# A change to a kernel

A Trainium2 kernel in Tile for eight cores. Each change is traced through the code before it is run; then its result is given, and at the end why.

## The inputs

From the reference program:

~~~python
D_MODEL = 1024
BATCH = 1
SEQ = 256
DEPTH = 2
CHUNK = 64
RMS_EPS = 1e-6
CONV_WIDTH = D_MODEL // 2
SHORT_CONV_K = 3
SB_HEADS = 8
SB_HEAD_DIM = 64
SB_WIDTH = SB_HEADS * SB_HEAD_DIM
Q_BLOCK = 128
EVEN_PROJ = 3 * CONV_WIDTH + 3 * SB_WIDTH
EVEN_MIX = CONV_WIDTH + SB_WIDTH
D_INNER = 2 * D_MODEL
SSM_HEAD_DIM = 64
SSM_HEADS = D_INNER // SSM_HEAD_DIM
SSM_GROUPS = 8
SSM_HPG = SSM_HEADS // SSM_GROUPS
SSM_STATE = 128
SSM_CONV_K = 4
SSM_CONV_DIM = D_INNER + 2 * SSM_GROUPS * SSM_STATE
ODD_PROJ = D_INNER + SSM_CONV_DIM + SSM_HEADS
N_EXPERT_GROUPS = 4
EXPERTS_PER_GROUP = 8
N_EXPERTS = N_EXPERT_GROUPS * EXPERTS_PER_GROUP
TOP_K_EXPERT = 2
EXPERT_FF = 512
MOE_BLOCK = 256
kernel_name = 'hybrid_conv_stickbreak_ssd_hmoe'
~~~

The reference program's inputs, by name, type and shape, before any split over the cores:

~~~text
x: bfloat16 [1, 256, 1024]
even_w_in: bfloat16 [1, 1024, 3072]
even_conv_w: bfloat16 [1, 3, 512]
even_w_out: bfloat16 [1, 1024, 1024]
odd_in_proj: bfloat16 [1, 1024, 6176]
odd_conv_w: bfloat16 [1, 4, 4096]
odd_conv_b: bfloat16 [1, 4096]
odd_dt_bias: bfloat16 [1, 32]
odd_a_log: bfloat16 [1, 32]
odd_d_skip: bfloat16 [1, 32]
odd_norm_w: bfloat16 [1, 2048]
odd_out_proj: bfloat16 [1, 2048, 1024]
norm_mix: bfloat16 [2, 1024]
norm_ffn: bfloat16 [2, 1024]
router_g_w: bfloat16 [2, 1024, 4]
router_g_b: bfloat16 [2, 4]
router_e_w: bfloat16 [2, 4, 1024, 8]
router_e_b: bfloat16 [2, 4, 8]
expert_w_gate: bfloat16 [2, 32, 1024, 512]
expert_w_up: bfloat16 [2, 32, 1024, 512]
expert_w_down: bfloat16 [2, 32, 512, 1024]
final_norm: bfloat16 [1024]
~~~

## The kernel

This version passes the check below. Parts that the changes do not touch are left out, as marked.

~~~python
# ... lines 1 to 5 stand in the diff
F32 = mybir.dt.float32
I32 = mybir.dt.int32
ALU = mybir.AluOpType
ACT = mybir.ActivationFunctionType
AX = mybir.AxisListType
ET = mybir.EngineType
D = 1024
EPS = 1e-6
# ... lines 14 to 37 stand in the diff
    out = outs[0]
    import contextlib
    es = contextlib.ExitStack()
    with es:
        cp = es.enter_context(tc.sbuf_pool(name="cp", bufs=1))
        wp = es.enter_context(tc.sbuf_pool(name="wp", bufs=4))
        wk = es.enter_context(tc.sbuf_pool(name="wk", bufs=1))
        sm = es.enter_context(tc.sbuf_pool(name="sm", bufs=2))
        pp = es.enter_context(tc.psum_pool(name="pp", bufs=6))
        pq = es.enter_context(tc.psum_pool(name="pq", bufs=2))
        es.enter_context(nc.allow_non_contiguous_dma("parameter vectors and column slices"))
        def ps():
            return pp.tile([128, 512], F32, name="ps", tag="ps")
        def psm():
            return pq.tile([128, 512], F32, name="pm", tag="pm")
        S.preload_act_table_set("natural_log_exp_and_others")
        x2 = ins["x"][0].rearrange("(j p) d -> p j d", p=128)
# ... lines 55 to 86 stand in the diff
            w, b = wr[l], rb[l]
            return [
                (w[:, 0:4], ins["router_g_w"][l][own, :]),
                (w[:, 4:36].rearrange("p (g e) -> p g e", g=4), ins["router_e_w"][l][:, own, :].rearrange("g p e -> p g e")),
# ... lines 91 to 112 stand in the diff
        def wdma(dst, src, gate=None):
            d = SY.dma_start(out=dst, in_=src)
            if gate is not None:
                tc.add_manual_dep(d.ins, gate.ins.name, SYNC, reason="weights behind the exchange")
        def alloc_experts():
            return [
                (
                    wp.tile([128, 8, 512], BF, name="wg", tag="wg"),
                    wp.tile([128, 8, 512], BF, name="wu", tag="wu"),
                    wp.tile([128, 4, D], BF, name="wd", tag="wd"),
                )
                for _ in range(4)
            ]
        def load_part(ew, l, g, which, half, gate=None):
            e = bass.ds(pid + g * 8, 1)
# ... lines 128 to 141 stand in the diff
                SY.dma_start(out=dst, in_=src)
        ipw = ins["odd_in_proj"][0].rearrange("(k p) c -> p k c", p=128)
        win1 = cp.tile([128, 8, 772], BF, name="win1")
        wout1 = cp.tile([128, 16, 128], BF, name="wout1")
        W1 = [(768, pid * 4 + 6144, 4), (0, pid * 128 + 4096, 128), (128, pid * 128 + 5120, 128), (256, pid * 256 + 2048, 256), (512, pid * 256, 256)]
        def load_win1(i, gate=None):
            dst, src, n = W1[i]
            wdma(win1[:, :, dst : dst + n], ipw[:, :, bass.ds(src, n)], gate)
        epsc = cp.tile([128, 1], F32, name="epsc")
# ... lines 151 to 158 stand in the diff
            S.activation(dst[:], lt[:], ACT.Exp, scale=-0.5)
# ... lines 160 to 181 stand in the diff
        pab = ps()
        pcv = ps()
        for k in range(8):
            T.matmul(pab[:, 0:256], lhsT=win0[:, k, 0:128], rhs=hnT[:, k, :], start=(k == 0), stop=(k == 7))
        for k in range(8):
            T.matmul(pab[:, 256:512], lhsT=win0[:, k, 128:256], rhs=hnT[:, k, :], start=(k == 0), stop=(k == 7))
        qT = wk.tile([128, 256], BF, name="qT")
        kT = wk.tile([128, 256], BF, name="kT")
        S.activation(qT[64:128, :], pab[64:128, 0:256], ACT.Copy, scale=0.125)
        V.tensor_copy(kT[64:128, :], pab[64:128, 256:512])
        gc = wk.tile([64, 256], F32, name="gc", tag="yd", bufs=2)
        S.copy(gc[:], pab[0:64, 0:256])
        upad = wk.tile([64, 258], F32, name="upad")
        V.memset(upad[:, 0:2], 0.0)
        V.tensor_tensor(upad[:, 2:258], pab[0:64, 256:512], gc[:], ALU.mult)
        for j in range(2):
            for k in range(8):
                T.matmul(pcv[:, 256 + j * 64 : 320 + j * 64], lhsT=hnT[:, k, j * 128 : (j + 1) * 128], rhs=win0[:, k, 320:384], start=(k == 0), stop=(k == 7))
        for k in range(8):
# ... lines 201 to 208 stand in the diff
        c2 = wk.tile([64, 256], F32, name="c2", tag="zr", bufs=2)
        V.scalar_tensor_tensor(c2[:], upad[:, 1:257], pf[0:64, 37:38], c1[:], ALU.mult, ALU.add)
        c3 = wk.tile([64, 256], F32, name="c3", tag="yd", bufs=2)
        V.scalar_tensor_tensor(c3[:], upad[:, 2:258], pf[0:64, 38:39], c2[:], ALU.mult, ALU.add)
        V.tensor_tensor(mix[0:64, :], pcv[0:64, 0:256], c3[:], ALU.mult)
        def zmm(dst, last):
            T.matmul(dst[:, 0:256], lhsT=kT[64:128, 0:128], rhs=qT[64:128, :], start=True, stop=last)
            T.matmul(dst[:, 256:384], lhsT=kT[64:128, 128:256], rhs=qT[64:128, 128:256], start=True, stop=last)
        pz = ps()
        zmm(pz, True)
        az = wk.tile([128, 384], F32, name="az", tag="el", bufs=2)
        S.activation(az[:], pz[:, 0:384], ACT.Abs)
        S.activation(az[:], az[:], ACT.Exp, scale=-1.0)
        S.activation(az[:], az[:], ACT.Ln, bias=1.0)
        sp = wk.tile([128, 3, 128], BF, name="sp", tag="mt", bufs=2)
        spf = sp[:].rearrange("p a b -> p (a b)")
        V.scalar_tensor_tensor(spf, pz[:, 0:384], 0.0, az[:], ALU.max, ALU.add)
        V.tensor_tensor(sp[:, 0::2, :], sp[:, 0::2, :], UTS.unsqueeze(1).to_broadcast([128, 2, 128]), ALU.mult)
        pz2 = ps()
        T.matmul(pz2[:, 0:256], lhsT=kT[64:128, 0:128], rhs=qT[64:128, :], start=True, stop=False)
        T.matmul(pz2[:, 0:128], lhsT=IDN, rhs=MNEG, start=False, stop=False)
        T.matmul(pz2[:, 0:256], lhsT=NLI, rhs=spf[:, 0:256], start=False, stop=False)
        T.matmul(pz2[:, 128:256], lhsT=NEG1, rhs=spf[:, 256:384], start=False, stop=True)
        T.matmul(pz2[:, 256:384], lhsT=kT[64:128, 128:256], rhs=qT[64:128, 128:256], start=True, stop=False)
        T.matmul(pz2[:, 256:384], lhsT=IDN, rhs=MNEG, start=False, stop=False)
        T.matmul(pz2[:, 256:384], lhsT=NLI, rhs=spf[:, 256:384], start=False, stop=True)
        att = wk.tile([128, 384], BF, name="att", tag="mt", bufs=2)
        S.activation(att[:], pz2[:, 0:384], ACT.Exp)
# ... lines 237 to 243 stand in the diff
                inc = cc.remote_dma_broadcast_einops(dst, src, remote_sem=r, repeat=pattern)
                cc.wait_inc(r, inc, acquire=[dst])
                return cc.last_trigger
        def gather2(d0, s0, d1, s1, p0="R p f -> S p R f", p1="R p f -> S p R f"):
            with tc.collective(replica_groups=GROUPS8, shared_outs=[d0, d1], sems=2) as cc:
                r0, r1 = cc.sems
                i0 = cc.remote_dma_broadcast_einops(d0, s0, remote_sem=r0, repeat=p0)
                i1 = cc.remote_dma_broadcast_einops(d1, s1, remote_sem=r1, repeat=p1)
                cc.wait_inc(r0, i0, acquire=[d0])
                cc.wait_inc(r1, i1, acquire=[d1])
                return cc.last_trigger
        def alltoall(dst, src):
            with tc.collective(replica_groups=GROUPS8, shared_outs=[dst], sems=1) as cc:
                (r,) = cc.sems
                inc = cc.remote_dma_broadcast_einops(dst, src, remote_sem=r, rearrange="R p S f -> S p R f")
                cc.wait_inc(r, inc, acquire=[dst])
                return cc.last_trigger
        pxr = pp.tile([128, 256], BF, name="pxr", tag="ps")
        for j in range(2):
# ... lines 263 to 279 stand in the diff
            V.tensor_scalar(hw[:], h[:], pf[:, wcol : wcol + 1], None, ALU.mult)
            sq = wk.tile([128, 256], BF, name="sq", tag="sq", bufs=2)
            S.activation(sq[:], h[:], ACT.Square)
            pl = psm()
            for j in range(2):
                js = slice(j * 128, (j + 1) * 128)
                T.matmul(pl[:, j * n : j * n + 1], lhsT=sq[:, js], rhs=ONES[:, 0:1], start=True, stop=True)
                if wrt is not None:
                    T.matmul(pl[:, j * n + 2 : j * n + 38], lhsT=hw[:, js], rhs=wrt[:], start=True, stop=True)
            lg = wk.tile([128, 2, n], F32, name="lg" + tag)
            V.memset(lg[:, :, 1:2], 0.0)
            plv = pl[:, 0 : 2 * n].rearrange("p (j c) -> p j c", j=2)
            V.tensor_copy(lg[:, :, 0:1], plv[:, :, 0:1])
            if wrt is not None:
                V.tensor_copy(lg[:, :, 2:38], plv[:, :, 2:38])
            lall = cp.tile([128, 8, 2 * n], F32, name="lall" + tag)
            pt = pq.tile([128, 2, 128], BF, name="ptx", tag="pm")
# ... lines 297 to 305 stand in the diff
            rstd_of(rs, L[:, :, 0])
            hnt = wk.tile([128, 2, 8, 128], BF, name="hnt", tag="B")
            hv = hall[:].rearrange("p r (j d) -> p j r d", j=2)
            if wrt is None:
                V.tensor_scalar(hnt[:, 0], hv[:, 0], rs[:, 0:1], None, ALU.mult)
            else:
                S.activation(hnt[:, 0], hv[:, 0], ACT.Copy, scale=rs[:, 0:1])
            S.activation(hnt[:, 1], hv[:, 1], ACT.Copy, scale=rs[:, 1:2])
            return L, rs, hnt, sent
# ... lines 315 to 320 stand in the diff
            gl = lt[:, :, 0:4]
            gm = sm.tile([128, 2, 1], F32, name="gm")
            V.tensor_reduce(gm[:], gl, axis=AX.X, op=ALU.max)
            dd = wk.tile([128, 2, 9], F32, name="dd", tag="dd")
            V.tensor_tensor(dd[:, :, 5:9], gl, gm[:].to_broadcast([128, 2, 4]), ALU.subtract)
            pen = sm.tile([128, 2, 4, 1], F32, name="pen")
            V.tensor_scalar(pen[:, :, :, 0], dd[:, :, 5:9], 0.0, -BIG, ALU.is_lt, ALU.mult)
            lm = wk.tile([128, 2, 4, 8], F32, name="lm", tag="lm")
            le = lt[:, :, 4:36].rearrange("p j (g e) -> p j g e", g=4)
            V.tensor_tensor(lm[:], le, pen[:].to_broadcast([128, 2, 4, 8]), ALU.add)
            m8 = sm.tile([128, 2, 8], F32, name="m8")
            for j in range(2):
                V.max(m8[:, j, :], lm[:, j].rearrange("p g e -> p (g e)"))
            lo = sm.tile([128, 2, 4], F32, name="lo")
            V.tensor_copy(lo[:], lm[:, :, :, bass.ds(pidv, 1)].rearrange("p j g o -> p j (g o)"))
            sel = sm.tile([128, 2, 4], BF, name="sel")
            V.tensor_tensor(sel[:], lo[:], m8[:, :, 1:2].to_broadcast([128, 2, 4]), ALU.is_ge)
            V.tensor_tensor(dd[:, :, 0:4], lo[:], m8[:, :, 0:1].to_broadcast([128, 2, 4]), ALU.subtract)
            V.tensor_tensor(dd[:, :, 4:5], m8[:, :, 1:2], m8[:, :, 0:1], ALU.subtract)
            ee = wk.tile([128, 2, 9], F32, name="ee", tag="ee")
            ei = S.activation(ee[:], dd[:], ACT.Exp)
            with tc.issue_after(ei.ins):
                S.preload_act_table_set(SILU_SET)
            pc = psm()
            T.matmul(pc[:, 0:4], lhsT=UTI, rhs=sel[:, 0, :], start=True, stop=True)
            T.matmul(pc[:, 4:8], lhsT=UTI, rhs=sel[:, 1, :], start=True, stop=False)
            T.matmul(pc[:, 4:8], lhsT=ONES, rhs=sel[:, 0, :], start=False, stop=True)
            T.matmul(pc[:, 8:12], lhsT=ONES, rhs=sel[:, 0, :], start=True, stop=False)
            T.matmul(pc[:, 8:12], lhsT=ONES, rhs=sel[:, 1, :], start=False, stop=True)
            p1 = wk.tile([128, 8, 1], F32, name="p1", tag="p1")
            V.tensor_tensor(p1[:, :, 0], pc[:, 0:8], sel[:].rearrange("p j g -> p (j g)"), ALU.mult)
            gs = sm.tile([128, 2], F32, name="gs")
            V.tensor_reduce(gs[:], ee[:, :, 5:9], axis=AX.X, op=ALU.add)
            den = sm.tile([128, 2], F32, name="den")
            V.scalar_tensor_tensor(den[:], ee[:, :, 4], 1.0, gs[:], ALU.add, ALU.mult)
            V.reciprocal(den[:], den[:])
            ga = sm.tile([128, 2, 4], F32, name="ga")
            V.tensor_tensor(ga[:], ee[:, :, 0:4], sel[:], ALU.mult)
            gsum = sm.tile([128, 2], F32, name="gsum")
            V.tensor_reduce(gsum[:], ga[:], axis=AX.X, op=ALU.add)
            gt = wk.tile([128, 2], BF, name="gt", tag="gt")
            V.tensor_tensor(gt[:], gsum[:], den[:], ALU.mult)
            ysb = wk.tile([128, 8, 256], BF, name="ysb" + tag, tag="Dd")
            def round_(rnd, first):
                oh = wk.tile([128, 2, 4, CAP], BF, name="oh", tag="oh")
                ohv = oh[:].rearrange("p j g c -> p (j g) c")
                if first:
                    pos = p1
                else:
                    pos = wk.tile([128, 8, 1], F32, name="posr", tag="posr")
                    V.tensor_scalar(pos[:], p1[:], float(-CAP * rnd), None, ALU.add)
                V.tensor_tensor(ohv, IOTA.unsqueeze(1).to_broadcast([128, 8, CAP]), pos[:].to_broadcast([128, 8, CAP]), ALU.is_equal)
                ohf = oh[:].rearrange("p j g c -> p j (g c)")
                xg = wk.tile([128, 8, 256], BF, name="xg", tag="A")
                for kk in range(4):
                    pg = ps()
                    for u in range(2):
                        k = kk * 2 + u
                        for j in range(2):
                            T.matmul(pg[:, u * 256 : (u + 1) * 256], lhsT=hnt[:, j, k, :], rhs=ohf[:, j, :], start=(j == 0), stop=(j == 1))
                    dst = xg[:, 2 * kk : 2 * kk + 2, :].rearrange("p k c -> p (k c)")
                    if kk % 2 == 0:
                        V.tensor_copy(dst, pg[:])
                    else:
                        S.copy(dst, pg[:])
                pt = pq.tile([128, 2, 256], BF, name="pst", tag="pm")
                for q in range(2):
                    for j in range(2):
                        T.transpose(pt[:, q, j * 128 : (j + 1) * 128], ohf[:, j, q * 128 : (q + 1) * 128], IDN)
                st = wk.tile([128, 2, 256], BF, name="st", tag="st")
                V.tensor_copy(st[:], pt[:])
                pgt = psm()
# ... lines 393 to 395 left out
                gsl = sm.tile([128, 2], F32, name="gsl")
                V.tensor_copy(gsl[:], pgt[:, 0:2])
                hb = wk.tile([128, 4, 4, CAP], BF, name="hb", tag="hb")
                osb = wk.tile([128, 2, D], BF, name="osb", tag="C")
                for q in range(2):
                    pos_ = [ps(), ps()]
                    for eo in range(2):
                        e = q * 2 + eo
                        wg, wu, wd = ew[e]
                        pgu = ps()
                        for side, w in ((0, wg), (1, wu)):
                            for m in range(4):
                                c0 = side * 256 + m * CAP
                                for k in range(8):
                                    T.matmul(pgu[:, c0 : c0 + CAP], lhsT=w[:, k, m * 128 : (m + 1) * 128], rhs=xg[:, k, e * CAP : (e + 1) * CAP], start=(k == 0), stop=(k == 7))
# ... lines 411 to 437 stand in the diff
            cmx = nc.values_load(cnt[0:1, 0:1], engines=[ET.PE, ET.DVE, ET.Activation], min_val=0, max_val=256)
            with tc.If(cmx > CAP) as cmp:
                for rnd in range(1, 256 // CAP):
                    round_(rnd, False)
# ... lines 442 to 454 stand in the diff
                for dst, src in late[(Q0 + i) * per : (Q0 + i + 1) * per]:
                    wdma(dst, src, gate)
            for i in range(3):
                load_win1(i, gate)
# ... lines 459 to 475 stand in the diff
        S.activation(sq1[:], h2[:], ACT.Square)
# ... lines 477 to 486 stand in the diff
            load_part(ew1, 1, *p_, sent)
        pb = psm()
        T.matmul(pb[:, 0:256], lhsT=onesf[:], rhs=ss8[:], start=True, stop=True)
        for j in range(2):
            T.matmul(pb[:, 256 + j : 257 + j], lhsT=ss8[:, j * 128 : (j + 1) * 128], rhs=onesf[:, 0:1], start=True, stop=True)
# ... lines 492 to 506 stand in the diff
                T.matmul(pdt[:, j * 4 : j * 4 + 4], lhsT=hwT[:, k, j * 128 : (j + 1) * 128], rhs=win1[:, k, 768:772], start=(k == 0), stop=(k == 7))
        dv = sm.tile([128, 2, 4], F32, name="dv")
        for j in range(2):
            V.scalar_tensor_tensor(dv[:, j, :], pdt[:, j * 4 : j * 4 + 4], rsall[:, 256 + j : 257 + j], hpf[:, 0:4], ALU.mult, ALU.add)
        da = sm.tile([128, 2, 4], F32, name="da")
        S.activation(da[:], dv[:], ACT.Abs)
        S.activation(da[:], da[:], ACT.Exp, scale=-1.0)
        S.activation(da[:], da[:], ACT.Ln, bias=1.0)
        dt = sm.tile([128, 2, 4, 1], F32, name="dt")
        V.scalar_tensor_tensor(dt[:, :, :, 0], dv[:], 0.0, da[:], ALU.max, ALU.add)
        dta = sm.tile([128, 2, 4], F32, name="dta")
        V.scalar_tensor_tensor(dta[:], dt[:, :, :, 0], -1.0, aneg[:].unsqueeze(1).to_broadcast([128, 2, 4]), ALU.mult, ALU.mult)
# ... lines 519 to 538 stand in the diff
        for hl in range(2):
            T.matmul(pcs[:, 4:8], lhsT=UTI, rhs=dhl[:, hl, 1, :], start=(hl == 0), stop=False)
# ... lines 541 to 563 stand in the diff
                o = hh * 256
                for hl in range(2):
                    bc = dhl[:, hl, 0, h_ : h_ + 1].to_broadcast([128, 128])
                    T.matmul(pbc[:, o : o + 128], lhsT=bc, rhs=UTI, start=(hl == 0), stop=(hl == 1))
                for hl in range(2):
                    bc0 = dhl[:, hl, 0, h_ : h_ + 1].to_broadcast([128, 128])
                    bc1 = dhl[:, hl, 1, h_ : h_ + 1].to_broadcast([128, 128])
                    T.matmul(pbc[:, o + 128 : o + 256], lhsT=bc0, rhs=ONES, start=(hl == 0), stop=False)
                    T.matmul(pbc[:, o + 128 : o + 256], lhsT=bc1, rhs=UTI, start=False, stop=(hl == 1))
            for hh in range(2):
                h_ = 2 * m + hh
                o = hh * 256
# ... lines 576 to 583 stand in the diff
                T.matmul(pyh[hh * 64 : hh * 64 + 64, 128:256], lhsT=xdt[:, 4 + h_, :], rhs=mt[:, 256:384], start=False, stop=True)
            yd = wk.tile([128, 256], F32, name="yd", tag="yd", bufs=2)
            V.scalar_tensor_tensor(yd[:], xbc[:, 2 + m, :], pf[:, 34 + m : 35 + m], pyh[:, 0:256], ALU.mult, ALU.add)
            V.tensor_tensor(yz[:, m, :], yd[:], zs[:, m, :], ALU.mult)
            V.tensor_tensor(ysq[:, m, :], yz[:, m, :], yz[:, m, :], ALU.mult)
        pn = ps()
        for m in range(2):
            T.matmul(pn[:, 0:256], lhsT=ONES, rhs=ysq[:, m, :], start=(m == 0), stop=(m == 1))
        rg = wk.tile([128, 256], F32, name="rg", tag="rsall")
# ... lines 593 to 603 stand in the diff
                i = 2 * r + m
                T.matmul(pw1[:, 0:256], lhsT=wout1[:, i, :], rhs=yall[:, r, m * 256 : (m + 1) * 256], start=(i == 0), stop=(i == 15))
        h3 = cp.tile([128, 256], F32, name="h3")
        V.tensor_tensor(h3[:], pw1[:, 0:256], h2[:], ALU.add)
        def stream1(gate):
            for p_ in parts[P2 + P3 :]:
                load_part(ew1, 1, *p_, gate)
        h4, _ = moe("b", 1, h3, 10, ew1, stream1)
        _, _, fin, _ = moe_send("c", h4, 11, None)
        o2 = out[0].rearrange("(j p) d -> p j d", p=128)
        SY.dma_start(out=o2[:, 0, :], in_=fin[:, 0].rearrange("p r d -> p (r d)"))
        S.dma_start(out=o2[:, 1, :], in_=fin[:, 1].rearrange("p r d -> p (r d)"))
~~~

## The check

Each version is built for the chip and then run in the instruction-level simulator with its race detector on. The run must end, and the outputs must be finite and agree with the reference within bounds. A version can fail by a data race, a semaphore race, a deadlock, NaN or inf, wrong values, a read of memory that it has not written, or a refusal by the build. The simulator fills memory that was never written with NaN and refuses most reads of bytes that still belong to an earlier tile. Tile gives a tile its slot at its first write; tiles of one tag take their slots in the order in which the code first writes them, while other ready work may be reordered; a deadlock over slots is found when the kernel is built. The race detector takes semaphore waits and drains, with what follows from them, as order. Queue order serves between TensorE's matmuls and transposes, except in the row-tile case below; on another engine it does not order a compute instruction's write after an earlier compute instruction's read, whatever the distance. It also counts as data races, when nothing orders them, two engines on one PSUM bank and 32-partition quadrant, reads included; two matmuls from different row tiles of one tiling mode into one bank and quadrant; and two Pool instructions in which different Q7 cores both read or both write the same 16 partitions, the cores being counted from each operand's start partition. A wait on an engine's compute instruction covers its earlier compute instructions. Most reads of SBUF or PSUM bytes last written under another tensor's name are refused, padding included.

## Change 1, to the kernel above

~~~diff
--- before.py
+++ after.py
@@ -1,5 +1,3 @@
-import numpy as np
-import ml_dtypes
 import concourse.bass as bass
 from concourse import mybir
 BF = mybir.dt.bfloat16
@@ -14,24 +12,11 @@
 CAP = 64
 GROUPS8 = [list(range(8))]
 BIG = 1.0e30
-Q0, Q1, P2, P3 = 5, 3, 14, 3
+Q0, Q1, P2, P3 = 5, 2, 11, 3
+W = (22, 10, 16, 8, 12)
 SILU_SET = "silu_and_others"
 def input_shard_spec():
     return {}
-def _const_blob():
-    p = np.arange(128)[:, None]
-    f = np.arange(128)[None, :]
-    parts = [
-        (p == f).astype(np.float32),
-        (p <= f).astype(np.float32),
-        (p < f).astype(np.float32),
-        -(p >= f).astype(np.float32),
-        -np.ones((128, 128), np.float32),
-        np.ones((128, 128), np.float32),
-        np.where(p < f, 0.0, -BIG).astype(np.float32),
-        np.broadcast_to(np.arange(1, CAP + 1, dtype=np.float32)[None, :], (128, CAP)),
-    ]
-    return np.concatenate(parts, axis=1).astype(ml_dtypes.bfloat16)
 def kernel(tc, ins, outs):
     nc = tc.nc
     V, S, G, T, SY = nc.vector, nc.scalar, nc.gpsimd, nc.tensor, nc.sync
@@ -55,32 +40,45 @@
         xt = wk.tile([128, 2, D], BF, name="xt", tag="A")
         SY.dma_start(out=xt[:, 0, :], in_=x2[:, 0, :])
         S.dma_start(out=xt[:, 1, :], in_=x2[:, 1, :])
-        blob = _const_blob()
-        cb_d = nc.inline_tensor(blob, name="cblob")
-        cb = cp.tile([128, blob.shape[1]], BF, name="cb")
-        S.dma_start(out=cb[:], in_=cb_d[:, :])
-        IDN, UTI, UTS = cb[:, 0:128], cb[:, 128:256], cb[:, 256:384]
-        NLI, NEG1, ONES, MNEG = cb[:, 384:512], cb[:, 512:640], cb[:, 640:768], cb[:, 768:896]
-        IOTA = cb[:, 896 : 896 + CAP]
-        pv = cp.tile([128, 40], BF, name="pv")
-        V.memset(pv[:], 0.0)
-        SY.dma_start(out=pv[:, 0:8], in_=ins["norm_mix"][0].rearrange("(k p) -> p k", p=128))
+        cb = cp.tile([128, 8, 128], BF, name="cb")
+        IDN, UTI, UTS, NLI, NEG1, ONES, MNEG = [cb[:, i, :] for i in range(7)]
+        IOTA = cb[:, 7, 0:CAP]
+        def select(dst, src, op, fill):
+            G.affine_select(out=dst, in_=src, compare_op=op, fill=fill, base=0, pattern=[[1, 128]], channel_multiplier=-1)
+        V.memset(ONES, 1.0)
+        V.memset(NEG1, -1.0)
+        zero = cp.tile([128, 256], BF, name="zero")
+        V.memset(zero[:], 0.0)
+        select(IDN, ONES, ALU.is_equal, 0.0)
+        select(UTI, ONES, ALU.is_ge, 0.0)
+        select(UTS, ONES, ALU.is_gt, 0.0)
+        V.tensor_scalar(NLI, UTS, -1.0, None, ALU.add)
+        V.tensor_scalar(MNEG, UTS, -1.0, BIG, ALU.add, ALU.mult)
+        G.iota(IOTA, pattern=[[1, CAP]], base=1, channel_multiplier=0, allow_small_or_imprecise_dtypes=True)
+        def warm(n):
+            w_ = psm()
+            for _ in range(n):
+                T.matmul(w_[:, 0:256], lhsT=zero[:, 0:128], rhs=zero[:], start=True, stop=True)
+        warm(W[0])
+        rowa = cp.tile([12, 128], BF, name="rowa")
+        V.memset(rowa[:], 0.0)
+        SY.dma_start(out=rowa[0:8, :], in_=ins["norm_mix"][0].rearrange("(k p) -> k p", p=128))
         pid = SY.partition_id()
         pidv = V.partition_id()
         win0 = cp.tile([128, 8, 384], BF, name="win0")
         w_in = ins["even_w_in"][0].rearrange("(k p) c -> p k c", p=128)
         for i, g in enumerate([1, 3, 2, 4, 0, 5]):
             SY.dma_start(out=win0[:, :, i * 64 : (i + 1) * 64], in_=w_in[:, :, bass.ds(pid * 64 + g * 512, 64)])
-        def col(ap1d, n=128):
-            return ap1d.rearrange("(p o) -> p o", o=1)
-        SY.dma_start(out=pv[0:64, 36:39], in_=ins["even_conv_w"][0][:, bass.ds(pid * 64, 64)].rearrange("k c -> c k"))
+        def row(ap1d):
+            return ap1d.rearrange("(o p) -> o p", o=1)
+        SY.dma_start(out=rowa[9:12, 0:64], in_=ins["even_conv_w"][0][:, bass.ds(pid * 64, 64)])
         own = bass.ds(pid * 128, 128)
         xsl = wk.tile([128, 2, 128], BF, name="xsl")
         SY.dma_start(out=xsl[:], in_=x2[:, :, own])
         wout0 = cp.tile([128, 8, 128], BF, name="wout0")
         SY.dma_start(out=wout0[0:64], in_=ins["even_w_out"][0][0:512, own].rearrange("(r p) c -> p r c", p=64))
         SY.dma_start(out=wout0[64:128], in_=ins["even_w_out"][0][512:1024, own].rearrange("(r p) c -> p r c", p=64))
-        SY.dma_start(out=pv[:, 8:9], in_=col(ins["norm_ffn"][0][own]))
+        SY.dma_start(out=rowa[8:9, :], in_=row(ins["norm_ffn"][0][own]))
         wr = [cp.tile([128, 36], BF, name=f"wr{l}") for l in range(2)]
         rb = [cp.tile([128, 36], BF, name=f"rb{l}") for l in range(2)]
         def router_loads(l):
@@ -91,22 +89,25 @@
                 (b[:, 0:4], ins["router_g_b"][l].partition_broadcast(128)),
                 (b[:, 4:36], ins["router_e_b"][l].flatten().partition_broadcast(128)),
             ]
-        pv2 = cp.tile([128, 28], BF, name="pv2")
+        rowb = cp.tile([25, 128], BF, name="rowb")
         hp = cp.tile([128, 12], BF, name="hp")
         four = bass.ds(pid * 4, 4)
+        cw, cbias = ins["odd_conv_w"][0], ins["odd_conv_b"][0]
         late = router_loads(0) + [
-            (pv2[:, 1:2], col(ins["norm_mix"][1][own])),
-            (pv2[:, 2:3], col(ins["norm_ffn"][1][own])),
-            (pv2[:, 3:4], col(ins["final_norm"][own])),
-        ]
-        for t, off in enumerate([pid * 128 + 2048, pid * 128 + 3072, pid * 256, pid * 256 + 128]):
-            late.append((pv2[:, 4 + 4 * t : 8 + 4 * t], ins["odd_conv_w"][0][:, bass.ds(off, 128)].rearrange("k c -> c k")))
-            late.append((pv2[:, 20 + t : 21 + t], col(ins["odd_conv_b"][0][bass.ds(off, 128)])))
-        late += [
-            (pv2[:, 24:26], ins["odd_norm_w"][0][bass.ds(pid * 256, 256)].rearrange("(m p) -> p m", p=128)),
             (hp[:, 0:4], ins["odd_dt_bias"][0][four].partition_broadcast(128)),
             (hp[:, 4:8], ins["odd_a_log"][0][four].partition_broadcast(128)),
             (hp[:, 8:12], ins["odd_d_skip"][0][four].partition_broadcast(128)),
+            (rowb[0:1, :], row(ins["norm_mix"][1][own])),
+            (rowb[1:2, :], row(ins["norm_ffn"][1][own])),
+            (rowb[2:3, :], row(ins["final_norm"][own])),
+        ]
+        for t, off in enumerate([pid * 128 + 2048, pid * 128 + 3072, pid * 256, pid * 256 + 128]):
+            late.append((rowb[3 + 4 * t : 7 + 4 * t, :], cw[:, bass.ds(off, 128)]))
+            if t < 2:
+                late.append((rowb[19 + t : 20 + t, :], row(cbias[bass.ds(off, 128)])))
+        late += [
+            (rowb[21:23, :], cbias[bass.ds(pid * 256, 256)].rearrange("(m p) -> m p", p=128)),
+            (rowb[23:25, :], ins["odd_norm_w"][0][bass.ds(pid * 256, 256)].rearrange("(m p) -> m p", p=128)),
         ] + router_loads(1)
         SYNC = mybir.DependencyInfo(mybir.DependencyClass.Sync, mybir.DependencyReason.DATA)
         NOSYNC = mybir.DependencyInfo(mybir.DependencyClass.NoSync, mybir.DependencyReason.DATA)
@@ -128,14 +129,14 @@
             t = ew[g][which]
             if which < 2:
                 src = ins[("expert_w_gate", "expert_w_up")[which]][l][e].rearrange("o (k p) f -> p (o k) f", p=128)
-                hs = slice(half * 4, half * 4 + 4)
+                sl = (slice(None), slice(half * 4, half * 4 + 4), slice(None))
             else:
                 src = ins["expert_w_down"][l][e].rearrange("o (m p) d -> p (o m) d", p=128)
-                hs = slice(half * 2, half * 2 + 2)
-            wdma(t[:, hs, :], src[:, hs, :], gate)
+                sl = (slice(None), slice(None), slice(half * 512, half * 512 + 512))
+            wdma(t[sl], src[sl], gate)
         parts = [(g, w, hf) for g in range(4) for w in range(3) for hf in range(2)]
         ew0 = alloc_experts()
-        per = 2
+        per = 4
         for i, p_ in enumerate(parts[0:Q0]):
             load_part(ew0, 0, *p_)
             for dst, src in late[i * per : (i + 1) * per]:
@@ -151,8 +152,7 @@
         V.memset(epsc[:], EPS)
         onesf = cp.tile([8, 128], F32, name="onesf")
         V.memset(onesf[:], 1.0)
-        pf0 = cp.tile([128, 8], F32, name="pf0")
-        V.tensor_copy(pf0[:], pv[:, 0:8])
+        pf = cp.tile([128, 40], F32, name="pf")
         def rstd_of(dst, src, n=D):
             lt = wk.tile(list(dst.shape), F32, name="lnv", tag=f"lnv{dst.shape[-1]}")
             S.activation(lt[:], src, ACT.Ln, bias=epsc[0 : dst.shape[0], :], scale=1.0 / n)
@@ -160,22 +160,27 @@
         ss0 = sm.tile([128, 2], F32, name="ss0")
         jk = wk.tile([128, 2, D], BF, name="jk", tag="C")
         S.activation(jk[:, 0, :], xt[:, 0, :], ACT.Square, accum_out=ss0[:, 0:1])
-        S.activation(jk[:, 1, :], xt[:, 1, :], ACT.Square, accum_out=ss0[:, 1:2])
-        rs0 = sm.tile([128, 2], F32, name="rs0")
-        rstd_of(rs0, ss0[:])
+        V.scalar_tensor_tensor(jk[:, 1, :], xt[:, 1, :], 1.0, xt[:, 1, :], ALU.mult, ALU.mult, accum_out=ss0[:, 1:2])
         hn = wk.tile([128, 2, D], BF, name="hn0", tag="B")
         for j in range(2):
-            V.tensor_scalar(hn[:, j, :], xt[:, j, :], rs0[:, j : j + 1], None, ALU.mult)
+            rs0 = sm.tile([128, 1], F32, name="rs0")
+            rstd_of(rs0, ss0[:, j : j + 1])
+            V.tensor_scalar(hn[:, j, :], xt[:, j, :], rs0[:], None, ALU.mult)
+        ppa = pq.tile([128, 16], BF, name="ppa", tag="pm")
+        T.transpose(ppa[:, 0:12], rowa[:], IDN[0:12, 0:12])
+        V.tensor_copy(pf[:, 0:9], ppa[:, 0:9])
+        V.tensor_copy(pf[:, 36:39], ppa[:, 9:12])
+        pf0 = pf
         hnT = wk.tile([128, 8, 256], BF, name="hnT0", tag="Dd")
         for half in range(2):
             pt = pp.tile([128, 4, 256], BF, name="pt", tag="ps")
-            for kk in range(4):
-                k = half * 4 + kk
-                for j in range(2):
+            for j in range(2):
+                for kk in range(4):
+                    k = half * 4 + kk
                     T.transpose(pt[:, kk, j * 128 : (j + 1) * 128], hn[:, j, k * 128 : (k + 1) * 128], IDN)
             for kk in range(4):
                 k = half * 4 + kk
-                if kk % 2 == 0:
+                if kk != 1:
                     V.tensor_scalar(hnT[:, k, :], pt[:, kk, :], pf0[:, k : k + 1], None, ALU.mult)
                 else:
                     S.activation(hnT[:, k, :], pt[:, kk, :], ACT.Copy, scale=pf0[:, k : k + 1])
@@ -201,8 +206,6 @@
             T.matmul(pcv[0:64, 0:256], lhsT=win0[:, k, 256:320], rhs=hnT[:, k, :], start=(k == 0), stop=(k == 7))
         vt = wk.tile([128, 2, 64], BF, name="vt")
         V.tensor_copy(vt[:], pcv[:, 256:384].rearrange("p (j c) -> p j c", j=2))
-        pf = cp.tile([128, 40], F32, name="pf")
-        V.tensor_copy(pf[:, 36:39], pv[:, 36:39])
         mix = wk.tile([128, 256], BF, name="mix")
         c1 = wk.tile([64, 256], F32, name="c1", tag="zr", bufs=2)
         V.tensor_scalar(c1[:], upad[:, 0:256], pf[0:64, 36:37], None, ALU.mult)
@@ -237,7 +240,7 @@
         po = ps()
         T.matmul(po[64:128, 0:256], lhsT=vt[:, 0, :], rhs=att[:, 0:256], start=True, stop=False)
         T.matmul(po[64:128, 128:256], lhsT=vt[:, 1, :], rhs=att[:, 256:384], start=False, stop=True)
-        S.copy(mix[64:128, :], po[64:128, 0:256])
+        mix_done = S.copy(mix[64:128, :], po[64:128, 0:256])
         def gather(dst, src, pattern="R p f -> S p R f"):
             with tc.collective(replica_groups=GROUPS8, shared_outs=[dst], sems=1) as cc:
                 (r,) = cc.sems
@@ -263,17 +266,18 @@
             T.transpose(pxr[:, j * 128 : (j + 1) * 128], xsl[:, j, :], IDN)
         h0 = cp.tile([128, 256], F32, name="h0")
         V.tensor_copy(h0[:], pxr[:])
-        V.tensor_copy(pf[:, 8:9], pv[:, 8:9])
         mall = cp.tile([128, 8, 256], BF, name="mall", tag="X0")
-        sent = gather(mall[:], mix[:])
+        gather(mall[:], mix[:])
+        warm(W[1])
         for p_ in parts[Q0 : Q0 + Q1]:
-            load_part(ew0, 0, *p_, sent)
+            load_part(ew0, 0, *p_, mix_done)
         pw = ps()
         for r in range(8):
             T.matmul(pw[:, 0:256], lhsT=wout0[:, r, :], rhs=mall[:, r, :], start=(r == 0), stop=(r == 7))
         h1 = cp.tile([128, 256], F32, name="h1")
         V.tensor_tensor(h1[:], pw[:, 0:256], h0[:], ALU.add)
         last_silu = [None]
+        ysb_last = [None]
         def moe_send(tag, h, wcol, wrt):
             n = 38 if wrt is not None else 2
             hw = wk.tile([128, 256], BF, name="hw", tag="hw", bufs=2)
@@ -297,9 +301,9 @@
             for j in range(2):
                 T.transpose(pt[:, j, :], hw[:, j * 128 : (j + 1) * 128], IDN)
             ht = wk.tile([128, 256], BF, name="ht" + tag)
-            V.tensor_copy(ht[:], pt[:].rearrange("p j c -> p (j c)"))
+            sent = V.tensor_copy(ht[:], pt[:].rearrange("p j c -> p (j c)"))
             hall = cp.tile([128, 8, 256], BF, name="hall" + tag, tag="X1")
-            sent = gather2(lall[:], lg[:].rearrange("p j c -> p (j c)"), hall[:], ht[:])
+            gather2(lall[:], lg[:].rearrange("p j c -> p (j c)"), hall[:], ht[:])
             L = wk.tile([128, 2, n], F32, name="L" + tag)
             V.tensor_reduce(L[:].rearrange("p j c -> p (j c)"), lall[:].rearrange("p r c -> p c r"), axis=AX.X, op=ALU.add)
             rs = wk.tile([128, 2], F32, name="rs" + tag)
@@ -315,6 +319,7 @@
         def moe(tag, l, h, wcol, ew, stream):
             L, rs, hnt, sent = moe_send(tag, h, wcol, wr[l])
             stream(sent)
+            warm(W[2])
             lt = wk.tile([128, 2, 36], F32, name="lt", tag="lt")
             for j in range(2):
                 V.scalar_tensor_tensor(lt[:, j, :], L[:, j, 2:38], rs[:, j : j + 1], rb[l][:], ALU.mult, ALU.add)
@@ -411,27 +416,32 @@
                         sg = wk.tile([128, 256], BF, name="sg", tag="sg", bufs=2)
                         last_silu[0] = S.activation(sg[:], pgu[:, 0:256], ACT.Silu)
                         V.tensor_tensor(hb[:, e].rearrange("p m c -> p (m c)"), pgu[:, 256:512], sg[:], ALU.mult)
-                    for eo in range(2):
-                        e = q * 2 + eo
-                        wd = ew[e][2]
-                        for nh in range(2):
+                    for nh in range(2):
+                        for eo in range(2):
+                            e = q * 2 + eo
+                            wd = ew[e][2]
                             for m in range(4):
                                 T.matmul(pos_[nh][eo * 64 : eo * 64 + 64, :], lhsT=hb[:, e, m, :], rhs=wd[:, m, nh * 512 : (nh + 1) * 512], start=(m == 0), stop=(m == 3))
-                    V.tensor_scalar(osb[:, q, 0:512], pos_[0][:], gsl[:, q : q + 1], None, ALU.mult)
-                    S.activation(osb[:, q, 512:1024], pos_[1][:], ACT.Copy, scale=gsl[:, q : q + 1])
-                for kk in range(4):
-                    py = ps()
-                    for u in range(2):
-                        k = kk * 2 + u
-                        for q in range(2):
-                            T.matmul(py[:, u * 256 : (u + 1) * 256], lhsT=osb[:, q, k * 128 : (k + 1) * 128], rhs=st[:, q, :], start=(q == 0), stop=(q == 1))
-                    dst = ysb[:, 2 * kk : 2 * kk + 2, :].rearrange("p k c -> p (k c)")
-                    if not first:
-                        V.tensor_tensor(dst, py[:], dst, ALU.add)
-                    elif kk % 2 == 0:
-                        V.tensor_copy(dst, py[:])
-                    else:
-                        S.copy(dst, py[:])
+                        hs = slice(nh * 512, nh * 512 + 512)
+                        if nh == 0:
+                            V.tensor_scalar(osb[:, q, hs], pos_[nh][:], gsl[:, q : q + 1], None, ALU.mult)
+                        else:
+                            S.activation(osb[:, q, hs], pos_[nh][:], ACT.Copy, scale=gsl[:, q : q + 1])
+                        if q == 0:
+                            continue
+                        for kk in (2 * nh, 2 * nh + 1):
+                            py = ps()
+                            for u in range(2):
+                                k = kk * 2 + u
+                                for qq in range(2):
+                                    T.matmul(py[:, u * 256 : (u + 1) * 256], lhsT=osb[:, qq, k * 128 : (k + 1) * 128], rhs=st[:, qq, :], start=(qq == 0), stop=(qq == 1))
+                            dst = ysb[:, 2 * kk : 2 * kk + 2, :].rearrange("p k c -> p (k c)")
+                            if not first:
+                                V.tensor_tensor(dst, py[:], dst, ALU.add)
+                            elif kk % 2 == 0:
+                                V.tensor_copy(dst, py[:])
+                            else:
+                                ysb_last[0] = S.copy(dst, py[:])
             cnt = wk.tile([128, 1], I32, name="cnt", tag="cnt")
             V.tensor_reduce(cnt[:], pc[:, 8:12], axis=AX.X, op=ALU.max)
             round_(0, True)
@@ -442,13 +452,23 @@
             pre = S.preload_act_table_set("natural_log_exp_and_others")
             tc.add_manual_dep(pre.ins, cmp.cond_inst.name, NOSYNC, reason="table after the branch")
             yr = cp.tile([128, 8, 256], BF, name="yr" + tag, tag="X0")
-            rec = alltoall(yr[:], ysb[:])
+            alltoall(yr[:], ysb[:])
+            warm(W[3])
             pr = ps()
             for r in range(8):
                 T.matmul(pr[:, 0:256], lhsT=IDN, rhs=yr[:, r, :], start=(r == 0), stop=(r == 7))
             hn_ = cp.tile([128, 256], F32, name="hm" + tag)
             V.tensor_tensor(hn_[:], pr[:, 0:256], h[:], ALU.add)
-            return hn_, rec
+            return hn_, ysb_last[0]
+        ppb = pq.tile([128, 26], BF, name="ppb", tag="pm")
+        T.transpose(ppb[:, 0:25], rowb[:], IDN[0:25, 0:25])
+        V.tensor_copy(pf[:, 9:34], ppb[:, 0:25])
+        hpf = cp.tile([128, 12], F32, name="hpf")
+        V.tensor_copy(hpf[:], hp[:])
+        aneg = cp.tile([128, 4], F32, name="aneg")
+        S.activation(aneg[:], hpf[:, 4:8], ACT.Exp)
+        V.tensor_copy(pf[0:64, 34:36], hpf[0:64, 8:12:2])
+        V.tensor_copy(pf[64:128, 34:36], hpf[64:128, 9:12:2])
         def stream0(gate):
             for i, p_ in enumerate(parts[Q0 + Q1 :]):
                 load_part(ew0, 0, *p_, gate)
@@ -459,17 +479,10 @@
         h2, rec = moe("a", 0, h1, 8, ew0, stream0)
         for i in (3, 4):
             load_win1(i, rec)
-        V.tensor_copy(pf[:, 9:34], pv2[:, 1:26])
         diag = cp.tile([128, 4, 4, 128], BF, name="diag")
         for t in range(4):
             for k in range(4):
                 V.tensor_scalar(diag[:, t, k, :], IDN, pf[:, 12 + 4 * t + k : 13 + 4 * t + k], None, ALU.mult)
-        hpf = cp.tile([128, 12], F32, name="hpf")
-        V.tensor_copy(hpf[:], hp[:])
-        aneg = cp.tile([128, 4], F32, name="aneg")
-        S.activation(aneg[:], hpf[:, 4:8], ACT.Exp)
-        V.tensor_copy(pf[0:64, 34:36], hpf[0:64, 8:12:2])
-        V.tensor_copy(pf[64:128, 34:36], hpf[64:128, 9:12:2])
         hw1 = wk.tile([128, 256], BF, name="hw", tag="hw", bufs=2)
         V.tensor_scalar(hw1[:], h2[:], pf[:, 9:10], None, ALU.mult)
         sq1 = wk.tile([128, 256], BF, name="sq", tag="sq", bufs=2)
@@ -477,10 +490,10 @@
         pss = psm()
         T.matmul(pss[0:1, 0:256], lhsT=ONES[:, 0:1], rhs=sq1[:], start=True, stop=True)
         ssr = sm.tile([1, 256], F32, name="ssr")
-        V.tensor_copy(ssr[:], pss[0:1, 0:256])
+        sent = V.tensor_copy(ssr[:], pss[0:1, 0:256])
         ss8 = cp.tile([8, 256], F32, name="ss8")
         hwT = cp.tile([128, 8, 256], BF, name="hwT", tag="X1")
-        sent = gather2(hwT[:], hw1[:], ss8[:], ssr[:], p1="R p f -> S (R p) f")
+        gather2(hwT[:], hw1[:], ss8[:], ssr[:], p1="R p f -> S (R p) f")
         wdma(wout1[:], ins["odd_out_proj"][0][:, own].rearrange("(k p) c -> p k c", p=128), sent)
         ew1 = alloc_experts()
         for p_ in parts[0:P2]:
@@ -492,15 +505,6 @@
         rsall = wk.tile([128, 258], F32, name="rsall", tag="rsall")
         rstd_of(rsall, pb[:, 0:258])
         rbc = rsall[:, 0:256]
-        xpad = wk.tile([128, 4, 260], BF, name="xpad")
-        V.memset(xpad[:, :, 0:4], 0.0)
-        xbc = wk.tile([128, 4, 256], BF, name="xbc")
-        zs = wk.tile([128, 2, 256], BF, name="zs")
-        for t in range(4):
-            pj = ps()
-            for k in range(8):
-                T.matmul(pj[:, 0:256], lhsT=win1[:, k, t * 128 : (t + 1) * 128], rhs=hwT[:, k, :], start=(k == 0), stop=(k == 7))
-            V.tensor_tensor(xpad[:, t, 4:260], pj[:, 0:256], rbc, ALU.mult)
         pdt = psm()
         for j in range(2):
             for k in range(8):
@@ -519,20 +523,15 @@
         dhl = sm.tile([128, 2, 2, 4], BF, name="dhl")
         V.tensor_copy(dhl[:, 0], dta[:])
         V.tensor_tensor(dhl[:, 1], dta[:], dhl[:, 0], ALU.subtract)
+        xpad = wk.tile([128, 4, 260], BF, name="xpad")
+        V.memset(xpad[:, :, 0:4], 0.0)
+        xbc = wk.tile([128, 4, 256], BF, name="xbc")
+        zs = wk.tile([128, 2, 256], BF, name="zs")
         for t in range(4):
-            pc_ = ps()
-            for k in range(4):
-                T.matmul(pc_[:, 0:256], lhsT=diag[:, t, k, :], rhs=xpad[:, t, k + 1 : k + 257], start=(k == 0), stop=(k == 3))
-            S.activation(xbc[:, t, :], pc_[:, 0:256], ACT.Silu, bias=pf[:, 28 + t : 29 + t])
-        for t in range(2):
             pj = ps()
             for k in range(8):
-                T.matmul(pj[:, 0:256], lhsT=win1[:, k, 512 + t * 128 : 640 + t * 128], rhs=hwT[:, k, :], start=(k == 0), stop=(k == 7))
-            zr = wk.tile([128, 256], F32, name="zr", tag="zr", bufs=2)
-            V.tensor_tensor(zr[:], pj[:, 0:256], rbc, ALU.mult)
-            last_silu[0] = S.activation(zs[:, t, :], zr[:], ACT.Silu)
-        with tc.issue_after(last_silu[0].ins):
-            S.preload_act_table_set("natural_log_exp_and_others")
+                T.matmul(pj[:, 0:256], lhsT=win1[:, k, t * 128 : (t + 1) * 128], rhs=hwT[:, k, :], start=(k == 0), stop=(k == 7))
+            V.tensor_tensor(xpad[:, t, 4:260], pj[:, 0:256], rbc, ALU.mult)
         pcs = psm()
         for hl in range(2):
             T.matmul(pcs[:, 0:4], lhsT=UTI, rhs=dhl[:, hl, 0, :], start=(hl == 0), stop=(hl == 1))
@@ -541,23 +540,8 @@
             T.matmul(pcs[:, 4:8], lhsT=ONES, rhs=dhl[:, hl, 0, :], start=False, stop=(hl == 1))
         ncs = sm.tile([128, 8], F32, name="ncs")
         V.tensor_scalar(ncs[:], pcs[:, 0:8], -1.0, None, ALU.mult)
-        pxt = pq.tile([128, 2, 256], BF, name="pxt", tag="pm")
+        lxs = []
         for m in range(2):
-            for j in range(2):
-                T.transpose(pxt[:, j, m * 128 : (m + 1) * 128], xbc[:, 2 + m, j * 128 : (j + 1) * 128], IDN)
-        xdt = wk.tile([128, 8, 64], BF, name="xdt")
-        V.tensor_tensor(xdt[:], pxt[:].rearrange("p j (h c) -> p (j h) c", h=4), dt[:].rearrange("p j h o -> p (j h) o").to_broadcast([128, 8, 64]), ALU.mult)
-        pcb = ps()
-        T.matmul(pcb[:, 0:256], lhsT=xbc[:, 0, 0:128], rhs=xbc[:, 1, :], start=True, stop=True)
-        T.matmul(pcb[:, 256:384], lhsT=xbc[:, 0, 128:256], rhs=xbc[:, 1, 128:256], start=True, stop=True)
-        cbm = wk.tile([128, 384], BF, name="cbm")
-        V.tensor_tensor(cbm[:, 0:128], pcb[:, 0:128], UTI, ALU.mult)
-        V.tensor_copy(cbm[:, 128:256], pcb[:, 128:256])
-        V.tensor_tensor(cbm[:, 256:384], pcb[:, 256:384], UTI, ALU.mult)
-        yz = wk.tile([128, 2, 256], BF, name="yz")
-        ysq = wk.tile([128, 2, 256], BF, name="ysq")
-        for m in range(2):
-            pyh = ps()
             pbc = ps()
             for hh in range(2):
                 h_ = 2 * m + hh
@@ -576,8 +560,47 @@
                 el = wk.tile([128, 384], F32, name="el", tag="el", bufs=2)
                 V.tensor_scalar(el[:, 0:256], pbc[:, o : o + 256], ncs[:, h_ : h_ + 1], 0.0, ALU.add, ALU.min)
                 V.tensor_scalar(el[:, 256:384], pbc[:, o + 128 : o + 256], ncs[:, 4 + h_ : 5 + h_], 0.0, ALU.add, ALU.min)
-                lx = wk.tile([128, 384], BF, name="lx", tag="lx", bufs=2)
-                S.activation(lx[:], el[:], ACT.Exp)
+                lx = wk.tile([128, 384], BF, name="lx", tag="lx", bufs=4)
+                li = S.activation(lx[:], el[:], ACT.Exp)
+                lxs.append(lx)
+        with tc.issue_after(li.ins):
+            pre = S.preload_act_table_set(SILU_SET)
+        for t in range(4):
+            pc_ = ps()
+            for k in range(4):
+                T.matmul(pc_[:, 0:256], lhsT=diag[:, t, k, :], rhs=xpad[:, t, k + 1 : k + 257], start=(k == 0), stop=(k == 3))
+            with tc.issue_after(pre.ins):
+                S.activation(xbc[:, t, :], pc_[:, 0:256], ACT.Silu, bias=pf[:, 28 + t : 29 + t])
+        for t in range(2):
+            pj = ps()
+            for k in range(8):
+                T.matmul(pj[:, 0:256], lhsT=win1[:, k, 512 + t * 128 : 640 + t * 128], rhs=hwT[:, k, :], start=(k == 0), stop=(k == 7))
+            zr = wk.tile([128, 256], F32, name="zr", tag="zr", bufs=2)
+            V.tensor_tensor(zr[:], pj[:, 0:256], rbc, ALU.mult)
+            with tc.issue_after(pre.ins):
+                last_silu[0] = S.activation(zs[:, t, :], zr[:], ACT.Silu)
+        with tc.issue_after(last_silu[0].ins):
+            S.preload_act_table_set("natural_log_exp_and_others")
+        pxt = pq.tile([128, 2, 256], BF, name="pxt", tag="pm")
+        for m in range(2):
+            for j in range(2):
+                T.transpose(pxt[:, j, m * 128 : (m + 1) * 128], xbc[:, 2 + m, j * 128 : (j + 1) * 128], IDN)
+        xdt = wk.tile([128, 8, 64], BF, name="xdt")
+        V.tensor_tensor(xdt[:], pxt[:].rearrange("p j (h c) -> p (j h) c", h=4), dt[:].rearrange("p j h o -> p (j h) o").to_broadcast([128, 8, 64]), ALU.mult)
+        pcb = ps()
+        T.matmul(pcb[:, 0:256], lhsT=xbc[:, 0, 0:128], rhs=xbc[:, 1, :], start=True, stop=True)
+        T.matmul(pcb[:, 256:384], lhsT=xbc[:, 0, 128:256], rhs=xbc[:, 1, 128:256], start=True, stop=True)
+        cbm = wk.tile([128, 384], BF, name="cbm")
+        V.tensor_tensor(cbm[:, 0:128], pcb[:, 0:128], UTI, ALU.mult)
+        V.tensor_copy(cbm[:, 128:256], pcb[:, 128:256])
+        V.tensor_tensor(cbm[:, 256:384], pcb[:, 256:384], UTI, ALU.mult)
+        yz = wk.tile([128, 2, 256], BF, name="yz")
+        ysq = wk.tile([128, 2, 256], BF, name="ysq")
+        for m in range(2):
+            pyh = ps()
+            for hh in range(2):
+                h_ = 2 * m + hh
+                lx = lxs[h_]
                 mt = wk.tile([128, 384], BF, name="mt", tag="mt", bufs=2)
                 V.tensor_tensor(mt[:], lx[:], cbm[:], ALU.mult)
                 T.matmul(pyh[hh * 64 : hh * 64 + 64, 0:256], lhsT=xdt[:, h_, :], rhs=mt[:, 0:256], start=True, stop=False)
@@ -593,11 +616,12 @@
         rstd_of(rg, pn[:, 0:256], 256)
         yn = wk.tile([128, 512], BF, name="yn")
         for m in range(2):
-            V.scalar_tensor_tensor(yn[:, m * 256 : (m + 1) * 256], yz[:, m, :], pf[:, 32 + m : 33 + m], rg[:], ALU.mult, ALU.mult)
+            yn_done = V.scalar_tensor_tensor(yn[:, m * 256 : (m + 1) * 256], yz[:, m, :], pf[:, 32 + m : 33 + m], rg[:], ALU.mult, ALU.mult)
         yall = cp.tile([128, 8, 512], BF, name="yall", tag="X0")
-        sent = gather(yall[:], yn[:])
+        gather(yall[:], yn[:])
+        warm(W[4])
         for p_ in parts[P2 : P2 + P3]:
-            load_part(ew1, 1, *p_, sent)
+            load_part(ew1, 1, *p_, yn_done)
         pw1 = ps()
         for r in range(8):
             for m in range(2):
~~~

### Trace

1. The diff in order.
- Imports, `_const_blob` and the `cblob` load go. `Q1, P2` become 2 and 11, and `W` is new.
- `cb` becomes `[128, 8, 128]`, built by memsets, `G.affine_select`, `G.iota` and two `V.tensor_scalar`. `zero` (cp) and `warm` (PSUM tag `pm`) are new.
- `rowa` [12,128] and `rowb` [25,128] replace `pv` and `pv2`; `late` is reordered; `per` is 4.
- `load_part` splits the down weights by column.
- `pf` replaces `pf0`, filled from transposes `ppa` and `ppb` (tag `pm`). `rs0` is per `j`; one square sum moves to VectorE.
- Gates become compute instructions (`mix_done`, `sent`, `ysb_last`, `yn_done`).
- The down-projection loop is reordered by `nh`.
- `hpf`, `aneg` and the `pf` fills move ahead of `moe("a")`.
- In the SSD part, the `lx` work precedes the SiLUs; tag `lx` gets `bufs=4`.

2. Are the constants the same? The select value is `f - p`. `is_equal` gives p==f, `is_ge` gives p<=f, `is_gt` gives p<f. `NLI = UTS - 1` is 0 for p<f and -1 otherwise, which equals `-(p >= f)`. `MNEG = (UTS - 1) * BIG` is 0 or -BIG. `IOTA` counts 1 to 64. Columns 64 to 127 of block 7 stay unwritten and nobody reads them. All Pool operands are in SBUF and start at partition 0, so each Q7 core keeps its own 16 partitions. Values and engines agree.

3. Is every row of `rowa` written? `V.memset(rowa[:], 0.0)` covers it; loads fill rows 0–7, 8, and 9–11 (64 columns). The transpose gives 12 columns: 0–8 go to `pf[:, 0:9]`, 9–11 to `pf[:, 36:39]`, as the old columns were. The count is even, so paired transpose slots are whole words.

4. Is `rowb` complete before `ppb`? `late` has 4 + 3 + 3 + 6 + 2 + 4 = 22 entries. The first loop runs i = 0..4 with `per = 4`, issuing entries 0 to 19. Rows 0–2, 3–18, 19–20, 21–22 and 23–24 all lie in entries 7 to 17, and `hp` in 4 to 6. Entries 20 and 21 (`rb[1]`) go out at i = 0 of `stream0`. Row 21 maps to `pf` column 30 and row 24 to 33, as before. With 25 columns the transpose also zeroes slot 25; `ppb` is 26 wide, so that stays inside the tile.

5. Are all weight parts loaded? Layer 0 takes parts 0–4, 5–6 and 7–23. Layer 1 takes 0–10, 11–13 and 14–23. Each down half covers all four `m` and 512 columns, so the two halves fill `[128, 4, 1024]`.

6. Can a gate hang? `mix_done`, `sent` and `yn_done` are instructions traced before the DMAs that wait on them. `ysb_last[0]` is set only in the `first` branch at kk = 1 and 3, outside the `If`, and the last is kk = 3. No gate waits for something behind it.

7. Could PSUM slots deadlock? Tag `pm` has two slots. `w_` has no reader, so it is released after its matmuls. `ppa` and `ppb` are drained by VectorE copies. In `round_`, q = 1, tag `ps`: two `pgu`, `pos_[0]`, two `py`, then `pos_[1]`, two `py`. Each is evacuated by a line that needs no later tile of the tag, so the six slots turn over. `osb[:, qq, k*128...]` for kk = 0, 1 needs columns 0–511, written at `nh = 0`; kk = 2, 3 needs 512–1023, written at `nh = 1`.

8. Do four live `lx` tiles fit their tag? `lxs` holds h_ = 0..3 until the `mt` products, and `bufs=4` supplies four slots. `yd`, `zr` and `mt` keep two slots with short lives.

9. VectorE's sum of squares writes `ss0[:, 1:2]` in fp32, while ScalarE writes column 0. How that builder folds `accum_out` is not printed. Nothing here shows a wrong fold, so the verdict does not rest on it.

10. SBUF space grows mainly by `zero`, the row tiles and two `lx` slots. All tiles are printed, so the total can be formed. Slots are padded to 32 bytes; fewer partitions still reserve the bytes on all. `wp`: 4 × 3 × 8192 = 98304.

11. `cp`: `cb` 2048, `zero` 512, `rowa` 256, `rowb` 256, `win0` 6144, `wout0` 2048, `wr`/`rb` 4 × 96 = 384, `hp` 32, `win1` 12352, `wout1` 4096, `epsc` 32, `onesf` 512, `pf` 160, `h0`, `h1`, `h3` and two `hm` 5120, `X0` 8192 (`yall`), `X1` 4096, `lall` 2432 + 2432 + 128, `hpf` 64, `aneg` 32, `diag` 4096, `ss8` 1024. Sum 56448.

12. `wk`: tags A, B, C, Dd 16384; `xsl` 512; `lnv` 32 + 32 + 1056 + 1024 = 2144; `qT`, `kT` 1024; `yd` 2048; `upad` 1056; `vt` 256; `mix` 512; `zr` 2048; `el` 3072; `mt` 1536; `hw` 1024; `sq` 1024; `lg` 672; `ht` 1536; `L` 672; `rs` 96; `lt` 288; `dd`, `ee` 192; `lm` 256; `p1`, `gt`, `posr`, `cnt` 128; `oh` 1024; `st` 1024; `hb` 2048; `sg` 1024; `rsall` 1056; `xpad` 2080; `xbc` 2048; `zs` 1024; `xdt` 1024; `cbm` 768; `yz`, `ysq` 2048; `lx` 3072; `yn` 1024. Sum 55744.

13. `sm`, two slots each: seventeen tiles of 32 (544), `m8` 64, `ssr` 1024: 1632 × 2 = 3264. The total is 98304 + 56448 + 55744 + 3264 = 213760 bytes per partition.

14. The Trainium skill's SBUF page gives 224 KiB active less 16 KiB descriptor scratch, about 208 KiB or 212992 bytes. The new total is 768 above it. Check against the passing code: `cp` grew by 960, `lx` by 1536, `lnv1` by 32, so the old total was 211232, which fits by 1760. Without the padding the new total is near 212824 and would just fit, so the overflow rests on the 32-byte padding.

15. Weighing: traced data flow, gates, PSUM slots and indices close. The one fault is space: all pools stay open together, and the fourfold `lx`, `zero` and the row tiles carry the total past the limit. It would be met at allocation, before any run. The forecast is a build refusal, with doubt because the margin is under 1 KiB.

Verdict before the run: the build refuses it (chance of passing: 35 in 100).

### Result

The version was refused by the build.

~~~text
ValueError: Not enough space for pool "sm" with 3.1875 kb per partition, max_allocated=0 in MemoryType.SB. There was 2.28125 kb per partition left
Pool allocated at kernel.py:38
~~~

## Trying a fix

Step 13 computed the 3.1875 kb (3264 bytes) of `sm`, and step 14 foresaw the overflow. With 2.28125 kb (2336 bytes) left, 928 bytes are missing. `yn` begins after the last reader of `xdt`; both take 1024 bytes, so one shared `wk` slot closes the gap.

~~~diff
--- before.py
+++ after.py
@@ -586,5 +586,5 @@
             for j in range(2):
                 T.transpose(pxt[:, j, m * 128 : (m + 1) * 128], xbc[:, 2 + m, j * 128 : (j + 1) * 128], IDN)
-        xdt = wk.tile([128, 8, 64], BF, name="xdt")
+        xdt = wk.tile([128, 8, 64], BF, name="xdt", tag="xdt")
         V.tensor_tensor(xdt[:], pxt[:].rearrange("p j (h c) -> p (j h) c", h=4), dt[:].rearrange("p j h o -> p (j h) o").to_broadcast([128, 8, 64]), ALU.mult)
         pcb = ps()
@@ -615,5 +615,5 @@
         rg = wk.tile([128, 256], F32, name="rg", tag="rsall")
         rstd_of(rg, pn[:, 0:256], 256)
-        yn = wk.tile([128, 512], BF, name="yn")
+        yn = wk.tile([128, 512], BF, name="yn", tag="xdt")
         for m in range(2):
             yn_done = V.scalar_tensor_tensor(yn[:, m * 256 : (m + 1) * 256], yz[:, m, :], pf[:, 32 + m : 33 + m], rg[:], ALU.mult, ALU.mult)
~~~

Removing one 1024-byte slot from `wk` leaves 3360 bytes for the 3264 of `sm`, 96 to spare. `yn` depends through `rg`, `pn` and `ysq` on all matmuls that read `xdt`, so the shared slot cannot deadlock, and both halves of `yn` are written before `gather`. The thin margin and faults that the allocation error hid, such as the VectorE `accum_out`, remain the risks. Chance of passing: 77 in 100.

The patched version passed the check.

The run confirms that the kernel fits and that the `accum_out` line stays within bounds; it does not show the 96 spare bytes, and the patched version was not run on a chip. The patch cures the fault for the check and keeps the whole change. It gives up no overlap, since `yn` already needs every reader of `xdt` through `pn`. The slot of `ysq`, also 1024 bytes and last read for `pn`, would have served too.

## Why change 1 failed

The rule comes from the message: a pool must fit in what the pools opened before it leave of SBUF per partition. `sm` itself did not grow; the pools `cp` and `wk` did, by 960 and 1568 bytes, the latter being 1536 for `lx` and 32 for the new tag `lnv1`. Without these 2528 bytes the passing kernel had 1600 spare, and that spare was all that protected it.

On a chip. The build refuses this version, so no program exists and nothing reaches a chip.

The trace in hindsight. Steps 10 to 14 decided it, with the right cause. Step 14 is false in two figures: "768 above" is 928 by the message, and "fits by 1760" is 1600. The printed tiles do add up to 213760, as steps 11 to 13 say. The 160 bytes missing lie outside that sum, and nothing printed shows where: the usable limit, a call that takes SBUF of its own, or lines 393 to 395, which are left out. So step 10's "All tiles are printed, so the total can be formed" claimed more than the text shows. The message settles the doubt about padding: its figure for `sm` is the padded sum, where the unpadded tiles would take 2888 bytes. The refusal says nothing of `accum_out` in step 9, but the patched version keeps that line and passed the check.

To carry over. When a change to a nearly full kernel adds constant tiles, raises `bufs` or makes new tags through a shape in the tag name, add every open pool's padded bytes per partition before trusting the rest, since the refusal names the pool that no longer fits, here the last one, which need not be the one that grew.
